# A change to a kernel

A Trainium2 kernel in Tile for eight cores. Each change is traced through the code before it is run; then its result is given, and at the end why.

## The inputs

From the reference program:

~~~python
D_MODEL = 2048
BATCH = 1
SEQ = 256
DEPTH = 1
CHUNK = 64
EPS = 1e-6
M_WIDTH = D_MODEL // 2
M_HEADS = 4
M_HEAD_DIM = M_WIDTH // M_HEADS
CONV_WIDTH = 4
S_WIDTH = D_MODEL // 4
S_GROUP = 16
S_GROUPS = S_WIDTH // S_GROUP
S_STATE = 64
STEP_MIN = 1e-3
STEP_MAX = 1e-1
N_BRANCH = 2
IN_COLS = 2 * M_WIDTH + S_WIDTH + N_BRANCH * D_MODEL
FFN_HIDDEN = ((-(-8 * D_MODEL // 3) + 255) // 256) * 256
kernel_name = 'hybrid_mlstm_s5_gated_block'
_first_inputs = setup_float32
_narrow_inputs = setup_float32
~~~

The reference program's inputs, by name, type and shape, before any split over the cores:

~~~text
x: bfloat16 [1, 256, 2048]
norm_mix_g: bfloat16 [1, 2048]
w_in: bfloat16 [1, 2048, 6656]
conv_w: bfloat16 [1, 4, 1024]
conv_b: bfloat16 [1, 1024]
w_q: bfloat16 [1, 4, 256, 256]
w_k: bfloat16 [1, 4, 256, 256]
w_v: bfloat16 [1, 4, 256, 256]
w_if: bfloat16 [1, 3072, 8]
b_if: bfloat16 [1, 8]
mh_norm_g: bfloat16 [1, 1024]
skip: bfloat16 [1, 1024]
w_up_m: bfloat16 [1, 1024, 2048]
s5_a_re: bfloat16 [1, 32, 64]
s5_a_im: bfloat16 [1, 32, 64]
s5_log_step: bfloat16 [1, 32]
s5_b_re: bfloat16 [1, 32, 64, 16]
s5_b_im: bfloat16 [1, 32, 64, 16]
s5_c_re: bfloat16 [1, 32, 16, 64]
s5_c_im: bfloat16 [1, 32, 16, 64]
s5_d: bfloat16 [1, 512]
w_glu: bfloat16 [1, 512, 512]
b_glu: bfloat16 [1, 512]
w_up_s: bfloat16 [1, 512, 2048]
b_gate: bfloat16 [1, 4096]
w_out: bfloat16 [1, 2048, 2048]
norm_ffn_g: bfloat16 [1, 2048]
w_ffn_gate: bfloat16 [1, 2048, 5632]
w_ffn_up: bfloat16 [1, 2048, 5632]
w_ffn_down: bfloat16 [1, 5632, 2048]
norm_final_g: bfloat16 [2048]
~~~

## The kernel

This version passes the check below. Parts that the changes do not touch are left out, as marked.

~~~python
import math
import numpy as np
import ml_dtypes
import concourse.bass as bass
from concourse import mybir
from concourse.libnrt import PhysicalAddress, logical_to_physical_core_id
from concourse.replica_groups import get_dma_mask_from_physical
BF = mybir.dt.bfloat16
F32 = mybir.dt.float32
AF = mybir.ActivationFunctionType
OP = mybir.AluOpType
ALL8 = ("core_a", "core_b", "hbm")
HEAD = ("core_a", "core_b")
EPS = 1e-6
MAGIC = 12582912.0
def input_shard_spec():
    return {
        "conv_w": (None, None, HEAD),
        "conv_b": (None, HEAD),
        "w_q": (None, HEAD, None, None),
        "w_k": (None, HEAD, None, None),
        "w_v": (None, HEAD, None, None),
# ... lines 23 to 39 left out
def _consts():
# ... lines 41 to 49 left out
    sel2 = (p[:, None] // 8 == p[None, :] // 8).astype(np.float64)
    cf = np.stack([p, 7 + 8 * q, 8 * q + r], axis=1)
    pc = np.zeros((8, 128, 2))
    for c in range(8):
# ... lines 54 to 57 left out
    f = np.float32
    return cb.astype(ml_dtypes.bfloat16), cf.astype(f), sel2.astype(f), pc.astype(f)
def kernel(tc, ins, outs):
    nc = tc.nc
    out = outs[0]
    V, S, G, T, SP = nc.vector, nc.scalar, nc.gpsimd, nc.tensor, nc.sync
# ... lines 64 to 67 left out
    dpc = nc.inline_tensor(npc, name="pc_tab")
    pid = SP.partition_id()
    par = pid % 2
    hd = pid // 2
    SYNC = mybir.DependencyInfo(mybir.DependencyClass.Sync, mybir.DependencyReason.DATA)
    with (
# ... lines 74 to 79 left out
    ):
        places = {
            "xs": (pra, 0), "wx": (pra, 8), "xT": (pra, 16), "wg0": (pra, 24), "wg1": (pra, 32), "wop": (pra, 40), "wu": (pra, 44),
            "bu": (pra, 0), "y1": (pra, 2), "y2": (pra, 4), "zz": (pra, 6),
            "lf": (pra, 8), "Fc": (pra, 9), "av": (pra, 10), "Mx": (pra, 11), "e2": (pra, 12), "zt": (pra, 13), "om": (pra, 14), "skx": (pra, 15),
# ... lines 85 to 91 left out
        def sb(shape, dt, name):
            if name in places:
                p, o = places[name]
                return p.tile(shape, dt, name=name, tag=name, offset=o * 1024)
            return pool.tile(shape, dt, name=name)
        def tp(shape, dt, tag):
            return tmp.tile(shape, dt, name=tag, tag=tag)
        cnt = [0]
        def ps(shape, dt=F32):
            cnt[0] += 1
            return psp.tile(shape, dt, name="ps%d" % cnt[0], tag="b")
        def ld(out, in_, eng=None, after=None):
            d = (eng or SP).dma_start(out=out, in_=in_)
            if after is not None:
                tc.add_manual_dep(d.ins, after.ins.name, SYNC, reason="order of loads")
            return d
        with tc.manual_schedule():
# ... lines 109 to 117 left out
            rE = sb([128, 8, 256], BF, "rE")
            rO = [sb([128, 8, 256], BF, "rO%d" % j) for j in range(2)]
            xs = sb([128, 2, 2048], BF, "xs")
            xv = ins["x"][0].rearrange("(tt p) d -> p tt d", p=128)
            cb = sb([128, 384], BF, "cb")
            cf = sb([128, 3], F32, "cf")
            pc = sb([128, 2], F32, "pc")
            gmix = sb([128, 16], BF, "gmix")
# ... lines 126 to 133 left out
            W = ins["w_in"][0].rearrange("(p k) c -> p k c", k=16)
            wx = sb([128, 16, 128], BF, "wx")
            wu = sb([128, 16, 64], BF, "wu")
            wop = sb([128, 16, 128], BF, "wop")
            wg = [sb([128, 16, 256], BF, "wg%d" % b) for b in range(2)]
            xT = sb([128, 16, 256], BF, "xT")
            for tt in range(2):
                for i in range(2):
# ... lines 142 to 144 left out
            ld(gmix[:], ins["norm_mix_g"][0].rearrange("(p k) -> p k", k=16), S)
            ld(cf[:], dcf[:], S)
            ld(prA[0:8, :], ins["conv_w"][0].rearrange("j (c p) -> (j c) p", p=128), G)
            ld(prS[0:2, :], ins["s5_a_re"][0].rearrange("(j q) p -> j (q p)", j=2), G)
            ld(prS[2:4, :], ins["s5_a_im"][0].rearrange("(j q) p -> j (q p)", j=2), G)
            ld(prA[8:10, :], ins["conv_b"][0].rearrange("(c p) -> c p", p=128), G)
            lsv = ins["s5_log_step"][0].rearrange("(j q) -> q j", q=2)
            for q in range(2):
                ld(ls[64 * q:64 * q + 64, :], lsv[q:q + 1, :].to_broadcast([64, 2]), G)
            for ri, nm in enumerate(("s5_b_re", "s5_b_im")):
                ld(sB[:, ri, :, :], ins[nm][0].rearrange("(j q) p c -> (q p) j c", j=2), G)
            for ri, nm in enumerate(("s5_c_re", "s5_c_im")):
                ld(sC[:, ri, :], ins[nm][0].rearrange("g c p -> (g c) p"), G)
            for i in range(2):
                ld(wx[:, 8 * i:8 * i + 8, :], W[:, 8 * i:8 * i + 8, bass.ds(pid * 128, 128)])
            ld(wu[:], W[:, :, bass.ds(2048 + pid * 64, 64)])
            ld(cb[:, 128:384], dcb[:, 128:384])
            wq = sb([128, 2, 256], BF, "wq")
            wk = sb([128, 2, 256], BF, "wk")
            wv = sb([128, 2, 256], BF, "wv")
            wif = sb([128, 5, 8], BF, "wif")
            ld(wq[:], ins["w_q"][0, 0].rearrange("(c p) e -> p c e", p=128))
            WIF = ins["w_if"][0]
            ld(wif[:, 0:2, :], WIF[bass.ds(hd * 256, 256), :].rearrange("(c p) g -> p c g", p=128))
            ld(wif[:, 2:4, :], WIF[bass.ds(hd * 256 + 1024, 256), :].rearrange("(c p) g -> p c g", p=128))
            ld(wif[:, 4, :], WIF[bass.ds(pid * 128 + 2048, 128), :])
            ld(bifr[:], ins["b_if"][0].rearrange("(g o) -> g o", o=1))
            ld(wop[:, 0:8, :], W[:, 0:8, bass.ds(1024 + pid * 128, 128)])
            ld(wk[:], ins["w_k"][0, 0].rearrange("(c p) e -> p c e", p=128))
            wvv = ins["w_v"][0, 0].rearrange("(c p) e -> p c e", p=128)
            ld(wv[:, :, 0:128], wvv[:, :, bass.ds(par * 128, 128)])
            ld(wv[:, :, 128:256], wvv[:, :, bass.ds(128 - par * 128, 128)])
            bgv = ins["b_gate"][0].rearrange("(b d) -> b d", b=2)
            for b in range(2):
                ld(prB[2 + 2 * b:4 + 2 * b, :], bgv[b, bass.ds(pid * 256, 256)].rearrange("(c p) -> c p", p=128))
            wglu = sb([128, 4, 512], BF, "wglu")
            wum = sb([128, 8, 256], BF, "wum")
            wus = sb([128, 4, 256], BF, "wus")
            xo = sb([128, 2, 256], BF, "xo")
            ident = cb[:, 0:128]
            maskc = cb[:, 128:384].rearrange("p (s j c) -> p s j c", s=2, j=2)
            negI = sb([128, 128], BF, "negI")
            ones = sb([128, 128], BF, "ones")
            mask = sb([128, 384], BF, "mask")
            wide = sb([128, 256], BF, "wide")
            selres = sb([128, 128], BF, "selres")
            iota = sb([128, 256], F32, "iota")
            sel2 = sb([128, 128], F32, "sel2")
            cc_cm = tc.collective(replica_groups=[list(range(8))],
                                  shared_outs=[t[:] for t in (rG, rS, rM, *rMg, rX, rQ, rR, *rD, rE, *rO)], sems=21)
            with cc_cm as cc:
                sems = iter(cc.sems)
                def exch(dst, src, dst_tile, **kw):
                    sem = next(sems)
                    inc = cc.remote_dma_broadcast_einops(dst, src, remote_sem=sem, **kw)
                    cc.wait_inc(sem, inc, acquire=[dst_tile[:]])
# ... lines 201 to 219 left out
                V.memset(ones[:], 1.0)
                V.tensor_tensor_scan(out=iota[:], data0=onec[:].to_broadcast([128, 256]), data1=onec[:].to_broadcast([128, 256]), initial=-1.0,
                                     op0=OP.mult, op1=OP.add)
                def warm(n):
                    pw_ = ps([128, 512])
                    for _ in range(n):
                        T.matmul(pw_[:, 0:256], lhsT=wz[:, 0:128], rhs=wz[:, 0:256], start=True, stop=True)
# ... lines 227 to 249 left out
                def sumsq(eng, tt, slot, o, n):
                    jk = sb([128, 1024], BF, "jk%d" % jkn[0])
                    jkn[0] += 1
                    xa = xs[:, tt, o:o + n]
                    if eng is S:
                        S.activation(jk[:, 0:n], xa, AF.Square, accum_out=ss[:, tt, slot:slot + 1])
                    else:
                        V.scalar_tensor_tensor(out=jk[:, 0:n], in0=xa, scalar=1.0, in1=xa, op0=OP.mult, op1=OP.mult, accum_out=ss[:, tt, slot:slot + 1])
                def radd(tt):
                    V.tensor_reduce(out=sst[:, tt:tt + 1], in_=ss[:, tt, :], axis=mybir.AxisListType.X, op=OP.add)
                def rnorm(tt):
                    S.activation(r1[:, tt:tt + 1], sst[:, tt:tt + 1], AF.Ln, scale=1.0 / 2048, bias=epst[:])
                    S.activation(r1[:, tt:tt + 1], r1[:, tt:tt + 1], AF.Exp, scale=-0.5)
                def mkdg(tt):
                    V.tensor_scalar(out=dg[:, tt, :], in0=ident, scalar1=r1[:, tt:tt + 1], scalar2=None, op0=OP.mult)
                xsv = xs[:].rearrange("p tt (q k) -> p tt k q", k=16)
                ptb = {}
                def xpose(tt, b):
                    pt = ps([128, 4, 128])
                    for kk in range(4):
                        T.matmul(pt[:, kk, :], lhsT=xsv[:, tt, 4 * b + kk, :], rhs=dg[:, tt, :], start=True, stop=True)
                    ptb[tt, b] = pt
                def evac_dve(tt, b):
                    V.tensor_tensor(out=xT[:, 4 * b:4 * b + 4, tt * 128:tt * 128 + 128], in0=ptb[tt, b][:],
                                    in1=gmf[:, 4 * b:4 * b + 4].unsqueeze(2).to_broadcast([128, 4, 128]), op=OP.mult)
                def evac_act(tt, b):
                    for kk in range(4):
                        k = 4 * b + kk
                        S.activation(xT[:, k, tt * 128:tt * 128 + 128], ptb[tt, b][:, kk, :], AF.Copy, scale=gmf[:, k:k + 1])
                sumsq(S, 0, 0, 0, 1024)
                sumsq(S, 0, 1, 1024, 512)
# ... lines 281 to 289 left out
                for b in range(4):
                    xpose(0, b)
                    if b == 1:
                        pA = ps([128, 14], BF)
                        T.transpose(pA[:, 0:10], prA[:], ident[0:10, 0:10])
                        T.transpose(pA[:, 10:14], prS[:], ident[0:4, 0:4])
                warm(2)
                V.tensor_copy(pcA[:], pA[:])
# ... lines 298 to 306 left out
                evac_dve(0, 3)
                G.tensor_tensor(out=rho[:], in0=are, in1=step[:], op=OP.mult)
                G.tensor_tensor(out=turn[:], in0=aim, in1=step[:], op=OP.mult)
                G.tensor_scalar(out=turn[:], in0=turn[:], scalar1=1.0 / (2 * math.pi), scalar2=None, op0=OP.mult)
                G.tensor_tensor(out=ph[:], in0=iota[:].unsqueeze(1).to_broadcast([128, 2, 256]),
                                in1=turn[:].unsqueeze(2).to_broadcast([128, 2, 256]), op=OP.mult)
                G.tensor_tensor(out=l2[:], in0=are, in1=are, op=OP.mult)
                G.tensor_tensor(out=l3[:], in0=aim, in1=aim, op=OP.mult)
                G.tensor_tensor(out=l2[:], in0=l2[:], in1=l3[:], op=OP.add)
                G.tensor_tensor(out=diag[:], in0=ident.unsqueeze(1).to_broadcast([128, 8, 128]),
                                in1=pcAb[:].unsqueeze(2).to_broadcast([128, 8, 128]), op=OP.mult)
                evac_act(1, 0)
                evac_dve(1, 1)
                S.activation(mag[:], rho[:], AF.Exp)
                evac_act(1, 2)
                evac_dve(1, 3)
                S.preload_act_table_set("silu_and_others")
                warm(4)
                V.tensor_scalar(out=rd[:], in0=ph[:], scalar1=MAGIC, scalar2=MAGIC, op0=OP.add, op1=OP.subtract)
                V.tensor_tensor(out=ph[:], in0=ph[:], in1=rd[:], op=OP.subtract)
                V.reciprocal(l2[:], l2[:])
                V.tensor_scalar(out=mask[:, 0:256], in0=iota[:], scalar1=cf[:, 0:1], scalar2=None, op0=OP.is_ge)
                V.tensor_copy(mask[:, 256:384], mask[:, 0:128])
                V.tensor_scalar(out=negI[:], in0=ident, scalar1=-1.0, scalar2=None, op0=OP.mult)
                V.tensor_scalar(out=wide[:], in0=iota[:], scalar1=cf[:, 1:2], scalar2=None, op0=OP.is_equal)
                V.tensor_scalar(out=selres[:], in0=iota[:, 0:128], scalar1=cf[:, 2:3], scalar2=None, op0=OP.is_equal)
                toks = [slice(0, 128), slice(128, 256)]
                def proj(dst, w, c0, cn, ks=range(16), tok=slice(0, 256)):
                    for k in ks:
                        T.matmul(dst, lhsT=w[:, k, c0:c0 + cn], rhs=xT[:, k, tok], start=(k == 0), stop=(k == 15))
                pxm = ps([128, 256])
                proj(pxm[:], wx, 0, 128)
                xmo = sb([128, 256], BF, "xmo")
                i_xmo = S.activation(xmo[:], pxm[:], AF.Copy)
                exch(rE[:], xmo[:], rE, repeat="R p f -> S p R f")
                ld(wop[:, 8:16, :], W[:, 8:16, bass.ds(1024 + pid * 128, 128)], after=i_xmo)
                ld(prB[0:1, :], ins["mh_norm_g"][:, :])
                ld(prB[1:2, :], ins["skip"][:, :])
                ld(prB[6:8, :], ins["norm_ffn_g"][0].rearrange("(c p) -> c p", p=128))
                ld(prB[8:12, :], ins["b_glu"][0].rearrange("(c p) -> c p", p=128))
                ld(s5d[:], ins["s5_d"][0].rearrange("(p o) -> p o", o=1))
                ld(pc[:], dpc[bass.ds(pid, 1), :, :].rearrange("o p f -> (o p) f"))
                def load_gate(b, k0, k1, after=None):
                    return ld(wg[b][:, k0:k1, :], W[:, k0:k1, bass.ds(2560 + b * 2048 + pid * 256, 256)], after=after)
                load_gate(1, 0, 8)
                load_gate(1, 8, 16)
                pu = ps([64, 256])
                proj(pu[:], wu, 0, 64)
                po = ps([128, 256])
                proj(po[:], wop, 0, 128, range(8))
                uT = sb([64, 256], BF, "uT")
                S.activation(s1[:], ph[:, :, 1], AF.Sin, scale=6.283185)
                S.activation(rd[:], ph[:], AF.Abs)
                S.activation(c1[:], rd[:, :, 1], AF.Sin, scale=-6.283185, bias=hpi[:])
                S.activation(sn[:], ph[:], AF.Sin, scale=6.283185)
                S.activation(cs[:], rd[:], AF.Sin, scale=-6.283185, bias=hpi[:])
                S.activation(uT[:], pu[:], AF.Copy)
                abr = sb([128, 2], F32, "abr")
                abi = sb([128, 2], F32, "abi")
                cfr = sb([128, 2], F32, "cfr")
                cfi = sb([128, 2], F32, "cfi")
                t1 = sb([128, 2], F32, "t1")
                t2 = sb([128, 2], F32, "t2")
                V.tensor_tensor(out=abi[:], in0=mag[:], in1=s1[:], op=OP.mult)
                V.tensor_tensor(out=abr[:], in0=mag[:], in1=c1[:], op=OP.mult)
                V.tensor_scalar(out=abr[:], in0=abr[:], scalar1=-1.0, scalar2=None, op0=OP.add)
                V.tensor_tensor(out=t1[:], in0=abi[:], in1=aim, op=OP.mult)
                V.tensor_tensor(out=cfi[:], in0=abi[:], in1=are, op=OP.mult)
                V.tensor_tensor(out=cfr[:], in0=abr[:], in1=are, op=OP.mult)
                V.tensor_tensor(out=t2[:], in0=abr[:], in1=aim, op=OP.mult)
                V.tensor_tensor(out=cfr[:], in0=cfr[:], in1=t1[:], op=OP.add)
                V.tensor_tensor(out=cfi[:], in0=cfi[:], in1=t2[:], op=OP.subtract)
                V.tensor_tensor(out=cfr[:], in0=cfr[:], in1=l2[:], op=OP.mult)
                V.tensor_tensor(out=cfi[:], in0=cfi[:], in1=l2[:], op=OP.mult)
                cfrb = cfr[:].unsqueeze(2).to_broadcast([128, 2, 16])
                cfib = cfi[:].unsqueeze(2).to_broadcast([128, 2, 16])
                bb = sb([128, 2, 2, 16], F32, "bb")
                u1 = sb([128, 2, 2, 16], F32, "u1")
                for ri in range(2):
                    V.tensor_tensor(out=bb[:, :, ri, :], in0=sB[:, ri, :, :], in1=cfrb, op=OP.mult)
                    V.tensor_tensor(out=u1[:, :, ri, :], in0=sB[:, 1 - ri, :, :], in1=cfib, op=OP.mult)
                V.tensor_copy(xm[:, :, 4:260], rE[:, bass.ds(pair, 2), :])
                V.tensor_tensor(out=bb[:, :, 0, :], in0=bb[:, :, 0, :], in1=u1[:, :, 0, :], op=OP.subtract)
                V.tensor_tensor(out=bb[:, :, 1, :], in0=bb[:, :, 1, :], in1=u1[:, :, 1, :], op=OP.add)
                Z = sb([128, 2, 2, 64], BF, "Z")
                sC2 = sb([64, 2, 2, 64], BF, "sC2")
                G.tensor_copy(sC2[:], sC[:].unsqueeze(2).to_broadcast([64, 2, 2, 64]))
                G.tensor_copy(xo[:], xs[:, :, bass.ds(pidG * 256, 256)])
                pcg = sb([64, 256], BF, "pcg")
                for i in range(2):
                    G.tensor_copy(pcg[:, 128 * i:128 * i + 128], pc[0:64, i:i + 1].to_broadcast([64, 128]))
                for j in range(2):
                    V.tensor_tensor(out=Z[:, j, :, :].rearrange("p r (g c) -> p r g c", c=16),
                                    in0=bb[:, j, :, :].unsqueeze(2).to_broadcast([128, 2, 4, 16]),
                                    in1=maskc[:, 0, j, :].rearrange("p (g c) -> p g c", c=16).unsqueeze(1).to_broadcast([128, 2, 4, 16]),
                                    op=OP.mult)
                xmt = xm[:, :, 4:260]
                xc = sb([128, 2, 256], BF, "xc")
                for c in range(2):
                    pv = ps([128, 256])
                    for jj in range(4):
                        T.matmul(pv[:], lhsT=diag[:, 2 * jj + c, :], rhs=xm[:, c, 1 + jj:257 + jj], start=(jj == 0), stop=(jj == 3))
                    S.activation(xc[:, c, :], pv[:], AF.Silu, bias=pcA[:, 8 + c:9 + c])
                BT = sb([64, 2, 2, 128], BF, "BT")
                pz = ps([64, 2, 2, 128], BF)
                for j in range(2):
                    for ri in range(2):
                        T.transpose(pz[:, j, ri, :], Z[:, j, ri, :], ident)
                V.tensor_copy(BT[:], pz[:])
                CT = sb([128, 3, 2, 64], BF, "CT")
                pct = ps([128, 2, 64], BF)
                for ri in range(2):
                    T.transpose(pct[:, ri, :], sC2[:, ri, :, :].rearrange("p a b -> p (a b)"), ident[0:64, 0:64])
                V.tensor_tensor(out=CT[:, 0:2, :, :], in0=pct[:, 0, :].unsqueeze(1).unsqueeze(1).to_broadcast([128, 2, 2, 64]), in1=maskc, op=OP.mult)
                V.tensor_tensor(out=CT[:, 2, :, :], in0=pct[:, 1, :].unsqueeze(1).to_broadcast([128, 2, 64]), in1=maskc[:, 1, :, :], op=OP.mult)
# ... lines 422 to 429 left out
                pk = [ps([128, 256]) for _ in range(2)]
                for w, dsts in ((wq, (pq[:, 0, :], pq[:, 1, :])), (wk, (pk[0][:], pk[1][:]))):
                    for e in range(2):
                        for c in range(2):
                            T.matmul(dsts[e], lhsT=w[:, c, e * 128:e * 128 + 128], rhs=xc[:, c, :], start=(c == 0), stop=(c == 1))
                V.tensor_copy(qT[:], pq[:])
                for e in range(2):
                    S.activation(kT[:, e, :], pk[e][:], AF.Copy, scale=0.0625)
                vT = sb([128, 256], BF, "vT")
                pvt = ps([128, 256])
                for c in range(2):
                    T.matmul(pvt[:], lhsT=wv[:, c, 0:128], rhs=xmt[:, c, :], start=(c == 0), stop=(c == 1))
                S.activation(vT[:], pvt[:], AF.Copy)
                bu = sb([128, 2, 2, 256], BF, "bu")
                pbs = [None, None]
                def drive(j):
                    pbs[j] = ps([128, 2, 256])
                    for ri in range(2):
                        T.matmul(pbs[j][:, ri, :], lhsT=BT[:, j, ri, :], rhs=uT[:], start=True, stop=True)
                    S.activation(bu[:, j, :, :], pbs[j][:], AF.Copy)
                drive(0)
                pg = ps([8, 256])
# ... lines 452 to 455 left out
                S.activation(gp[:, 0, :], pg[:], AF.Identity, bias=bif8[:])
                drive(1)
                zz = sb([128, 2, 2, 256], BF, "zz")
                y1 = sb([128, 2, 2, 256], BF, "y1")
                y2 = sb([128, 2, 2, 256], BF, "y2")
                csb = [cs[:, j, :].unsqueeze(1).to_broadcast([128, 2, 256]) for j in range(2)]
                snb = [sn[:, j, :].unsqueeze(1).to_broadcast([128, 2, 256]) for j in range(2)]
                V.tensor_tensor(out=y1[:, 0, :, :], in0=bu[:, 0, :, :], in1=csb[0], op=OP.mult)
                i_gp = V.scalar_tensor_tensor(out=gp[:, 1, :], in0=pg[:], scalar=bif8[:], in1=gp[:, 0, :], op0=OP.add, op1=OP.subtract)
                exch(rG[:].rearrange_multi_partition("(r g) i t -> r g i t", g=8), gp[:], rG, repeat="R g i t -> S R g i t")
                V.tensor_tensor(out=y2[:, 0, :, :], in0=bu[:, 0, :, :], in1=snb[0], op=OP.mult)
                load_gate(0, 0, 8, after=i_gp)
                load_gate(0, 8, 16)
                ld(wus[:], ins["w_up_s"][0].rearrange("(r p) c -> p r c", p=128))
                ld(wglu[:], ins["w_glu"][0].rearrange("(r p) c -> p r c", p=128))
                ld(wum[:], ins["w_up_m"][0].rearrange("(r p) c -> p r c", p=128))
                wout = sb([128, 8, 2, 256], BF, "wout")
                WO = ins["w_out"][0].rearrange("(r j p) c -> p r j c", j=2, p=128)
                ld(wout[:, :, 0, :], WO[:, :, 0, :])
                pB = ps([128, 12], BF)
                T.transpose(pB[:], prB[:], ident[0:12, 0:12])
                G.memset(rO[1][:], 0.0)
                pcB = sb([128, 12], F32, "pcB")
                pcH = sb([128, 12], F32, "pcH")
                S.activation(pcB[:], pB[:], AF.Copy)
                G.tensor_scalar(out=pcH[:], in0=pcB[:], scalar1=0.5, scalar2=None, op0=OP.mult)
                s5f = sb([64, 1], F32, "s5f")
                G.tensor_copy(s5f[:], s5d[:])
                proj(po[:], wop, 0, 128, range(8, 14))
                to = sb([128, 256], F32, "to")
                V.tensor_tensor(out=y1[:, 1, :, :], in0=bu[:, 1, :, :], in1=csb[1], op=OP.mult)
                V.tensor_tensor(out=y2[:, 1, :, :], in0=bu[:, 1, :, :], in1=snb[1], op=OP.mult)
                pzr = [None, None]
                def zrot(j):
                    pr_ = ps([128, 2, 256])
                    T.matmul(pr_[:, 0, :], lhsT=ident, rhs=y1[:, j, 0, :], start=True, stop=False)
                    T.matmul(pr_[:, 0, :], lhsT=ident, rhs=y2[:, j, 1, :], start=False, stop=True)
                    T.matmul(pr_[:, 1, :], lhsT=ident, rhs=y1[:, j, 1, :], start=True, stop=False)
                    T.matmul(pr_[:, 1, :], lhsT=negI[:], rhs=y2[:, j, 0, :], start=False, stop=True)
                    pzr[j] = pr_
                zrot(0)
                pif = [None, None]
                def gsum(i):
                    pif[i] = ps([128, 256])
                    for part in range(2):
                        T.matmul(pif[i][:], lhsT=pcg[:, 128 * i:128 * i + 128], rhs=rG[:, part, :], start=(part == 0), stop=(part == 1))
                gsum(1)
                lf = sb([128, 256], F32, "lf")
                S.activation(lf[:], pif[1][:], AF.Abs)
                S.activation(lf[:], lf[:], AF.Exp, scale=-1.0)
                S.activation(lf[:], lf[:], AF.Ln, bias=1.0)
                z1 = sb([128, 2, 256], F32, "z1")
                G.tensor_tensor(out=z1[:, 0, :], in0=y1[:, 1, 0, :], in1=y2[:, 1, 1, :], op=OP.add)
                G.tensor_tensor(out=z1[:, 1, :], in0=y1[:, 1, 1, :], in1=y2[:, 1, 0, :], op=OP.subtract)
                pzr[1] = z1
                proj(po[:], wop, 0, 128, range(14, 16))
                gsum(0)
                skx = sb([128, 256], F32, "skx")
                qa = sb([128, 256], F32, "qa")
                pg1 = [ps([128, 256]), None]
                proj(pg1[0][:], wg[1], 0, 128, range(4))
                proj(pg1[0][:], wg[1], 0, 128, range(4, 8))
                psc = ps([128, 384])
                for e in range(2):
                    T.matmul(psc[:, 0:256], lhsT=kT[:, e, 0:128], rhs=qT[:, e, :], start=(e == 0), stop=(e == 1))
                for e in range(2):
                    T.matmul(psc[:, 256:384], lhsT=kT[:, e, 128:256], rhs=qT[:, e, 128:256], start=(e == 0), stop=(e == 1))
                vs = sb([128, 2, 256], BF, "vs")
                pvs = ps([128, 2, 256])
                for t in range(2):
                    for c in range(2):
                        T.matmul(pvs[:, t, :], lhsT=xmt[:, c, t * 128:t * 128 + 128], rhs=wv[:, c, :], start=(c == 0), stop=(c == 1))
                def scan(j, ri):
                    mb = mag[:, j:j + 1].to_broadcast([128, 256])
                    V.tensor_tensor_scan(out=zz[:, j, ri, :], data0=mb, data1=pzr[j][:, ri, :], initial=0.0, op0=OP.mult, op1=OP.add)
                scan(0, 0)
                scan(0, 1)
# ... lines 533 to 537 left out
                V.scalar_tensor_tensor(out=lf[:], in0=pif[1][:], scalar=0.0, in1=lf[:], op0=OP.min, op1=OP.subtract)
                S.activation(to[:], po[:], AF.Relu, bias=forty[:])
                S.activation(to[:], to[:], AF.Exp, scale=-1.0, bias=forty[:])
                S.activation(to[:], to[:], AF.Ln, bias=1.0)
                S.activation(vs[:], pvs[:], AF.Copy)
                S.activation(to[:], to[:], AF.Exp, scale=-1.0)
                scan(1, 1)
                proj(pg1[0][:], wg[1], 0, 128, range(8, 16))
                pg0 = [ps([128, 256]), None]
                proj(pg0[0][:], wg[0], 0, 128, range(7))
                scm = sb([128, 384], F32, "scm")
                Fc = sb([128, 256], F32, "Fc")
# ... lines 550 to 553 left out
                for t in range(2):
                    jk2 = tp([128, 128], F32, "jk2")
                    V.scalar_tensor_tensor(out=jk2[:], in0=av[:, t * 128:t * 128 + 128], scalar=1.0, in1=ident, op0=OP.mult, op1=OP.mult,
                                           accum_out=ac[:, t:t + 1])
                Mx = sb([128, 256], F32, "Mx")
# ... lines 559 to 567 left out
                T.matmul(py[:], lhsT=CT[:, 2, 1, :], rhs=y2[:, 1, 0, :], start=False, stop=True)
                V.tensor_tensor(out=scm[:], in0=psc[:], in1=mask[:], op=OP.mult)
                dd0 = sb([128, 384], F32, "dd0")
                S.activation(dd0[:, 0:256], Mx[:], AF.Exp, scale=-1.0, bias=ac[:, 0:1])
# ... lines 572 to 575 left out
                def gate(b, c):
                    S.activation(gt[b][:, c, :], (pg0, pg1)[b][c][:], AF.Tanh, scale=0.5, bias=pcH[:, 2 + 2 * b + c:3 + 2 * b + c])
# ... lines 578 to 580 left out
                sc = sb([128, 384], BF, "sc")
                G.tensor_scalar(out=skx[:], in0=xc[:, bass.ds(parG, 1), :].rearrange("p o t -> p (o t)"), scalar1=pcB[:, 1:2], scalar2=None, op0=OP.mult)
                G.tensor_tensor(out=skx[:], in0=to[:], in1=skx[:], op=OP.mult)
                S.activation(e2[:], e2[:], AF.Exp, scale=-2.0, bias=lne[:])
                V.scalar_tensor_tensor(out=sc[:], in0=dd0[:], scalar=1.0, in1=scm[:], op0=OP.min, op1=OP.mult)
                V.scalar_tensor_tensor(out=ys[:], in0=uT[:], scalar=s5f[:], in1=py[:], op0=OP.mult, op1=OP.add)
                S.activation(yw[:], ys[:], AF.Square, scale=math.sqrt(0.044715))
                V.scalar_tensor_tensor(out=yw[:], in0=yw[:], scalar=1.0, in1=ys[:], op0=OP.add, op1=OP.mult)
                V.tensor_scalar(out=yw[:], in0=yw[:], scalar1=-26.0, scalar2=None, op0=OP.max)
                proj(pg0[0][:], wg[0], 0, 128, range(7, 12))
                pn = [ps([128, 256]) for _ in range(2)]
                pd = ps([128, 256])
# ... lines 593 to 600 left out
                S.activation(yw[:], yw[:], AF.Exp, scale=-1.5957691216)
                proj(pg0[0][:], wg[0], 0, 128, range(12, 16))
                pss = ps([128, 256])
                for e in (1, 0):
                    T.matmul(pss[:], lhsT=ones[:], rhs=sq[:, e, :], start=(e == 1), stop=(e == 0))
                pg1[1] = ps([128, 256])
                proj(pg1[1][:], wg[1], 128, 128, range(2))
                V.scalar_tensor_tensor(out=zt[:], in0=e2[:], scalar=1e17, in1=zt[:], op0=OP.min, op1=OP.max)
                V.scalar_tensor_tensor(out=zt[:], in0=pss[:], scalar=1.0 / 256, in1=zt[:], op0=OP.mult, op1=OP.add)
# ... lines 610 to 623 left out
                gate(0, 0)
                proj(pg1[1][:], wg[1], 128, 128, range(2, 16))
                gate(1, 1)
                yr = sb([128, 4, 256], BF, "yr")
# ... lines 628 to 631 left out
                for c in range(2):
                    for tt in range(2):
                        T.transpose(pxo[:, c, tt * 128:tt * 128 + 128], xo[:, tt, c * 128:c * 128 + 128], ident)
                xoT = sb([128, 2, 256], BF, "xoT")
                xog = sb([128, 2, 256], F32, "xog")
# ... lines 637 to 639 left out
                pgh = [ps([128, 128]) for _ in range(2)]
                proj(pgh[0][:], wg[0], 128, 128, range(16), toks[0])
                proj(pgh[1][:], wg[0], 128, 128, range(4), toks[1])
                WG = ins["w_ffn_gate"][0].rearrange("(r j p) c -> p r j c", j=2, p=128)
                WU = ins["w_ffn_up"][0].rearrange("(r j p) c -> p r j c", j=2, p=128)
                wf = [None, None]
                def load_f(j, i, g, after=None):
                    if wf[j] is None:
                        wf[j] = sb([128, 8, 1408], BF, "wf%d" % j)
                    ld(wf[j][:, 2 * i:2 * i + 2, 704 * g:704 * g + 704], (WU if g else WG)[:, 2 * i:2 * i + 2, j, :], after=after)
                ld(wout[:, :, 1, :], WO[:, :, 1, :], after=i_om)
                load_f(0, 0, 0)
                load_f(0, 0, 1)
# ... lines 653 to 660 left out
                for t, tok in enumerate(toks):
                    if t == 1:
                        proj(pgh[1][:], wg[0], 128, 128, range(4, 16), tok)
                    S.activation(gt[0][:, 1, tok], pgh[t][:], AF.Tanh, scale=0.5, bias=pcH[:, 3:4])
                    mg = sb([128, 2, 128], BF, "mg%d" % t)
# ... lines 666 to 679 left out
                    exch(rMg[t][:], mg[:], rMg[t], repeat="R p c f -> S p R c f")
                load_f(0, 1, 0, after=i_mg)
                warm(8)
                x1 = sb([128, 2, 256], BF, "x1")
# ... lines 684 to 704 left out
                def ffn_mm(i, j, rs=range(8), t=None):
                    tok = slice(0, 256) if t is None else toks[t]
                    for gu, o in ((None, 640),) if i == 5 else ((0, i * 128), (1, 768 + i * 128)):
                        dst = pf[5][:, tok] if i == 5 else pf[i][:, gu, tok]
                        for r in rs:
                            rhs = rX[:, :, r, j, :] if t is None else rX[:, t, r, j, :]
                            T.matmul(dst, lhsT=wf[j][:, r, o:o + 128], rhs=rhs, start=(j == 0 and r == 0 and gu != 1 and t == 0),
                                     stop=(j == 1 and r == 7 and gu != 0))
                load_f(0, 1, 1, after=i_xgs[0])
                load_f(0, 2, 0, after=i_x1)
                load_f(0, 2, 1)
                load_f(0, 3, 0)
# ... lines 717 to 726 left out
                for c in range(2):
                    for tt in range(2):
                        T.transpose(pxr[:, tt, c * 128:c * 128 + 128], x1[:, c, tt * 128:tt * 128 + 128], ident)
                pq2 = ps([128, 256])
                for c in range(2):
# ... lines 732 to 738 left out
                exch(rR[:].rearrange_multi_partition("(r q) tt f -> r q tt f", q=16), xr[:], rR,
                     rearrange="R (S q) tt f -> S R q tt f")
                load_f(1, 1, 1, after=i_xr)
                for i in (2, 3):
                    load_f(1, i, 0)
                    load_f(1, i, 1)
                WD = ins["w_ffn_down"][0]
                wfd = []
                for i in range(5):
                    wfd.append(sb([128, 2048], BF, "wfd%d" % i))
                    ld(wfd[i][:], WD[bass.ds(pid * 704 + i * 128, 128), :])
                wfd5 = sb([128, 4, 256], BF, "wfd5")
                wfd6 = sb([64, 512], BF, "wfd6")
                for o, pp in ((0, pid), (64, hd * 2 + (1 - par))):
                    ld(wfd5[o:o + 64, :, :], WD[bass.ds(pp * 704 + 640, 64), :].rearrange("p (f b) -> p f b", f=4)[:, :, bass.ds(par * 256, 256)])
                ld(wfd6[:], WD[bass.ds(pid * 704 + 640, 64), 1536:2048])
                ld(sel2[:], ds2[:])
                gf = sb([128, 256], BF, "gf")
# ... lines 757 to 774 left out
                for i in (5, 0, 1, 2, 3, 4):
# ... lines 776 to 792 left out
                    if i < 5:
                        V.tensor_tensor(out=hT[:, i, :], in0=ga[:, i, :], in1=ub[:, i, :], op=OP.mult)
                V.tensor_copy(hT[64:128, 5, :], rS[:, bass.ds(mate, 1), :].rearrange("p o f -> p (o f)"))
                S.preload_act_table_set("natural_log_exp_and_others")
                ov = out[0].rearrange("(tt r q) (e f) -> tt q e r f", tt=2, r=8, e=8)
# ... lines 798 to 800 left out
                def down_mm(part, k, js=(0, 1, 2, 3, 5, 4)):
# ... lines 802 to 809 left out
                    for h, pdn in enumerate(pds[part, k]):
                        for i in js:
# ... lines 812 to 816 left out
                            else:
                                T.matmul(pdn[:, bass.ds(parT * 256, 256)], lhsT=hT[:, 5, tok], rhs=wfd5[:, fc, :], start=False, stop=False)
                def down_out(part, k):
                    db, pd_ = dbs[part], pds[part, k]
                    if part == 4:
                        S.activation(db[:, k, cols[0]], pd_[0][:], AF.Copy)
                        r = V.tensor_copy(db[:, k, cols[1]], pd_[1][:])
                    elif k == 0:
                        r = V.tensor_copy(db[:, k, :], pd_[0][:])
                    else:
                        r = S.activation(db[:, k, :], pd_[0][:], AF.Copy)
                    if k == len(dparts[part][1]) - 1:
                        exch(rD[part][:].rearrange_multi_partition("(r q) k f -> r q k f", q=16), db[:], rD[part],
                             rearrange="R (S q) k f -> S R q k f")
                    return r
                def gather(tt, fcs):
                    if tt not in pz2:
                        pz2[tt] = ps([128, 256])
                        T.matmul(pz2[tt][:], lhsT=selres[:], rhs=rR[:, tt, :], start=True, stop=False)
                    for part, (t, fs) in enumerate(dparts):
                        for k, fc in enumerate(fs):
                            if t == tt and fc in fcs:
                                for h in range(2):
                                    e = 2 * fc + h
                                    T.matmul(pz2[tt][:], lhsT=wide[:, 7 - e:135 - e], rhs=rD[part][:, k, cols[h]], start=False, stop=(e == 7))
                def stats(tt):
                    s3[tt] = sb([128, 1], F32, "s3%d" % tt)
                    jkf = sb([128, 256], F32, "jkf%d" % tt)
                    zg[tt] = sb([128, 256], F32, "zg%d" % tt)
                    S.activation(jkf[:], pz2[tt][:], AF.Square, accum_out=s3[tt][:])
                    V.tensor_tensor(out=zg[tt][:], in0=pz2[tt][:], in1=gf[:], op=OP.mult)
                def scale(tt):
                    ps3 = ps([128, 1])
                    T.matmul(ps3[:], lhsT=sel2[:], rhs=s3[tt][:], start=True, stop=True)
                    r3[tt] = sb([128, 1], F32, "r3%d" % tt)
                    S.activation(r3[tt][:], ps3[:], AF.Ln, scale=1.0 / 2048, bias=epst[:])
                    S.activation(r3[tt][:], r3[tt][:], AF.Exp, scale=-0.5)
                ob = [sb([128, 256], BF, "ob%d" % j) for j in range(2)]
                def emit(tt):
                    V.tensor_scalar(out=ob[tt][:], in0=zg[tt][:], scalar1=r3[tt][:], scalar2=None, op0=OP.mult)
                def store(eng, tt, j):
                    return eng.dma_start(out=ov[tt].rearrange("q e r f -> (q e) r f")[64 * j:64 * j + 64], in_=rO[tt][64 * j:64 * j + 64, :, :])
                for part in range(2):
                    for k in range(2):
# ... lines 861 to 875 left out
                emit(0)
                exch(rO[0][:], ob[0][:], rO[0], repeat="R p f -> S p R f")
                down_out(3, 0)
                down_mm(4, 0)
                i_db = down_out(4, 0)
                for j in range(2):
                    st = store(SP, 0, j)
                    tc.add_manual_dep(st.ins, i_db.ins.name, SYNC, reason="order of stores")
# ... lines 884 to 889 left out
                for arm in tc.SwitchCoreId([mybir.EngineType.Pool], n=512):
# ... lines 891 to 893 left out
                    for j in range(4):
                        cc.remote_dma(rO[1][quarters[j], arm.logical % 8, :], ob[1][quarters[j], :], remote_sem=rsem[j], pid=pa.pnc, routing_id=pa.rid,
                                      dma_engine_mask=get_dma_mask_from_physical(arm.pa.phys, to_phys))
                    if arm.logical == first:
                        total = sum(get_dma_mask_from_physical(logical_to_physical_core_id(first + r, arm.node_id_4), to_phys).bit_count() for r in range(8))
                        for j in range(4):
                            cc.wait_inc(rsem[j], total, acquire=[rO[1][quarters[j], :, :]])
                for j in range(4):
                    dst = ov[1].rearrange("q e r f -> (q e) r f")[quarters[j]]
                    (SP if j % 2 == 0 else S).dma_start(out=dst, in_=rO[1][quarters[j], :, :])
~~~

## The check

Each version is built for the chip and then run in the instruction-level simulator with its race detector on. The run must end, and the outputs must be finite and agree with the reference within bounds. A version can fail by a data race, a semaphore race, a deadlock, NaN or inf, wrong values, a read of memory that it has not written, or a refusal by the build. The simulator fills memory that was never written with NaN and refuses most reads of bytes that still belong to an earlier tile. Tile gives a tile its slot at its first write; tiles of one tag take their slots in the order in which the code first writes them, while other ready work may be reordered; a deadlock over slots is found when the kernel is built.

## Change 1, to the kernel above

~~~diff
--- before.py
+++ after.py
@@ -163,17 +163,12 @@
             wk = sb([128, 2, 256], BF, "wk")
             wv = sb([128, 2, 256], BF, "wv")
             wif = sb([128, 5, 8], BF, "wif")
-            ld(wq[:], ins["w_q"][0, 0].rearrange("(c p) e -> p c e", p=128))
             WIF = ins["w_if"][0]
             ld(wif[:, 0:2, :], WIF[bass.ds(hd * 256, 256), :].rearrange("(c p) g -> p c g", p=128))
             ld(wif[:, 2:4, :], WIF[bass.ds(hd * 256 + 1024, 256), :].rearrange("(c p) g -> p c g", p=128))
             ld(wif[:, 4, :], WIF[bass.ds(pid * 128 + 2048, 128), :])
             ld(bifr[:], ins["b_if"][0].rearrange("(g o) -> g o", o=1))
-            ld(wop[:, 0:8, :], W[:, 0:8, bass.ds(1024 + pid * 128, 128)])
-            ld(wk[:], ins["w_k"][0, 0].rearrange("(c p) e -> p c e", p=128))
-            wvv = ins["w_v"][0, 0].rearrange("(c p) e -> p c e", p=128)
-            ld(wv[:, :, 0:128], wvv[:, :, bass.ds(par * 128, 128)])
-            ld(wv[:, :, 128:256], wvv[:, :, bass.ds(128 - par * 128, 128)])
+            ld(wop[:, 0:12, :], W[:, 0:12, bass.ds(1024 + pid * 128, 128)])
             bgv = ins["b_gate"][0].rearrange("(b d) -> b d", b=2)
             for b in range(2):
                 ld(prB[2 + 2 * b:4 + 2 * b, :], bgv[b, bass.ds(pid * 256, 256)].rearrange("(c p) -> c p", p=128))
@@ -325,11 +320,6 @@
                 V.tensor_scalar(out=rd[:], in0=ph[:], scalar1=MAGIC, scalar2=MAGIC, op0=OP.add, op1=OP.subtract)
                 V.tensor_tensor(out=ph[:], in0=ph[:], in1=rd[:], op=OP.subtract)
                 V.reciprocal(l2[:], l2[:])
-                V.tensor_scalar(out=mask[:, 0:256], in0=iota[:], scalar1=cf[:, 0:1], scalar2=None, op0=OP.is_ge)
-                V.tensor_copy(mask[:, 256:384], mask[:, 0:128])
-                V.tensor_scalar(out=negI[:], in0=ident, scalar1=-1.0, scalar2=None, op0=OP.mult)
-                V.tensor_scalar(out=wide[:], in0=iota[:], scalar1=cf[:, 1:2], scalar2=None, op0=OP.is_equal)
-                V.tensor_scalar(out=selres[:], in0=iota[:, 0:128], scalar1=cf[:, 2:3], scalar2=None, op0=OP.is_equal)
                 toks = [slice(0, 128), slice(128, 256)]
                 def proj(dst, w, c0, cn, ks=range(16), tok=slice(0, 256)):
                     for k in ks:
@@ -337,9 +327,14 @@
                 pxm = ps([128, 256])
                 proj(pxm[:], wx, 0, 128)
                 xmo = sb([128, 256], BF, "xmo")
-                i_xmo = S.activation(xmo[:], pxm[:], AF.Copy)
+                i_xmo = V.tensor_copy(xmo[:], pxm[:])
                 exch(rE[:], xmo[:], rE, repeat="R p f -> S p R f")
-                ld(wop[:, 8:16, :], W[:, 8:16, bass.ds(1024 + pid * 128, 128)], after=i_xmo)
+                ld(wq[:], ins["w_q"][0, 0].rearrange("(c p) e -> p c e", p=128), after=i_xmo)
+                ld(wk[:], ins["w_k"][0, 0].rearrange("(c p) e -> p c e", p=128))
+                wvv = ins["w_v"][0, 0].rearrange("(c p) e -> p c e", p=128)
+                ld(wv[:, :, 0:128], wvv[:, :, bass.ds(par * 128, 128)])
+                ld(wv[:, :, 128:256], wvv[:, :, bass.ds(128 - par * 128, 128)])
+                ld(wop[:, 12:16, :], W[:, 12:16, bass.ds(1024 + pid * 128, 128)])
                 ld(prB[0:1, :], ins["mh_norm_g"][:, :])
                 ld(prB[1:2, :], ins["skip"][:, :])
                 ld(prB[6:8, :], ins["norm_ffn_g"][0].rearrange("(c p) -> c p", p=128))
@@ -350,17 +345,29 @@
                     return ld(wg[b][:, k0:k1, :], W[:, k0:k1, bass.ds(2560 + b * 2048 + pid * 256, 256)], after=after)
                 load_gate(1, 0, 8)
                 load_gate(1, 8, 16)
-                pu = ps([64, 256])
-                proj(pu[:], wu, 0, 64)
+                V.tensor_scalar(out=mask[:, 0:256], in0=iota[:], scalar1=cf[:, 0:1], scalar2=None, op0=OP.is_ge)
+                V.tensor_copy(mask[:, 256:384], mask[:, 0:128])
+                V.tensor_scalar(out=negI[:], in0=ident, scalar1=-1.0, scalar2=None, op0=OP.mult)
+                V.tensor_scalar(out=wide[:], in0=iota[:], scalar1=cf[:, 1:2], scalar2=None, op0=OP.is_equal)
+                V.tensor_scalar(out=selres[:], in0=iota[:, 0:128], scalar1=cf[:, 2:3], scalar2=None, op0=OP.is_equal)
+                pu = ps([128, 2, 64])
+                for tt in range(2):
+                    for k in range(16):
+                        T.matmul(pu[:, tt, :], lhsT=xT[:, k, tt * 128:tt * 128 + 128], rhs=wu[:, k, :], start=(k == 0), stop=(k == 15))
                 po = ps([128, 256])
-                proj(po[:], wop, 0, 128, range(8))
+                proj(po[:], wop, 0, 128, range(12))
+                us = sb([128, 2, 64], BF, "us")
+                puT = ps([64, 256], BF)
+                for tt in range(2):
+                    T.transpose(puT[:, tt * 128:tt * 128 + 128], us[:, tt, :], ident)
                 uT = sb([64, 256], BF, "uT")
                 S.activation(s1[:], ph[:, :, 1], AF.Sin, scale=6.283185)
                 S.activation(rd[:], ph[:], AF.Abs)
                 S.activation(c1[:], rd[:, :, 1], AF.Sin, scale=-6.283185, bias=hpi[:])
+                S.activation(us[:], pu[:], AF.Copy)
                 S.activation(sn[:], ph[:], AF.Sin, scale=6.283185)
                 S.activation(cs[:], rd[:], AF.Sin, scale=-6.283185, bias=hpi[:])
-                S.activation(uT[:], pu[:], AF.Copy)
+                S.activation(uT[:], puT[:], AF.Copy)
                 abr = sb([128, 2], F32, "abr")
                 abi = sb([128, 2], F32, "abi")
                 cfr = sb([128, 2], F32, "cfr")
@@ -395,6 +402,7 @@
                 pcg = sb([64, 256], BF, "pcg")
                 for i in range(2):
                     G.tensor_copy(pcg[:, 128 * i:128 * i + 128], pc[0:64, i:i + 1].to_broadcast([64, 128]))
+                G.memset(rO[1][:], 0.0)
                 for j in range(2):
                     V.tensor_tensor(out=Z[:, j, :, :].rearrange("p r (g c) -> p r g c", c=16),
                                     in0=bb[:, j, :, :].unsqueeze(2).to_broadcast([128, 2, 4, 16]),
@@ -474,14 +482,13 @@
                 ld(wout[:, :, 0, :], WO[:, :, 0, :])
                 pB = ps([128, 12], BF)
                 T.transpose(pB[:], prB[:], ident[0:12, 0:12])
-                G.memset(rO[1][:], 0.0)
                 pcB = sb([128, 12], F32, "pcB")
                 pcH = sb([128, 12], F32, "pcH")
                 S.activation(pcB[:], pB[:], AF.Copy)
                 G.tensor_scalar(out=pcH[:], in0=pcB[:], scalar1=0.5, scalar2=None, op0=OP.mult)
                 s5f = sb([64, 1], F32, "s5f")
                 G.tensor_copy(s5f[:], s5d[:])
-                proj(po[:], wop, 0, 128, range(8, 14))
+                proj(po[:], wop, 0, 128, range(12, 16))
                 to = sb([128, 256], F32, "to")
                 V.tensor_tensor(out=y1[:, 1, :, :], in0=bu[:, 1, :, :], in1=csb[1], op=OP.mult)
                 V.tensor_tensor(out=y2[:, 1, :, :], in0=bu[:, 1, :, :], in1=snb[1], op=OP.mult)
@@ -508,7 +515,6 @@
                 G.tensor_tensor(out=z1[:, 0, :], in0=y1[:, 1, 0, :], in1=y2[:, 1, 1, :], op=OP.add)
                 G.tensor_tensor(out=z1[:, 1, :], in0=y1[:, 1, 1, :], in1=y2[:, 1, 0, :], op=OP.subtract)
                 pzr[1] = z1
-                proj(po[:], wop, 0, 128, range(14, 16))
                 gsum(0)
                 skx = sb([128, 256], F32, "skx")
                 qa = sb([128, 256], F32, "qa")
~~~

### Trace

1. Hunks in the diff's order.
- Loads before the projections: the `wq`, `wk`, `wv` loads leave this place; the first `wop` load grows from rows 0:8 to 0:12.
- Vector block before `proj`: the five instructions that write `mask`, `negI`, `wide`, `selres` leave.
- `xmo`: the evacuation of `pxm` goes from `S.activation` to `V.tensor_copy`; `wq`, `wk`, `wv` and `wop[:, 12:16, :]` are loaded on SP behind it.
- The five Vector instructions return after `load_gate(1, 8, 16)`. `pu` changes from [64, 256] to [128, 2, 64] with operands swapped. `po` takes `range(12)`. New are `us` (SBUF, BF) and `puT` (PSUM tag "b", BF). Two transposes read `us`; a Scalar copy writes `us`; the `uT` copy now reads `puT`.
- `G.memset(rO[1][:], 0.0)` moves up to follow the `pcg` copies.
- Later `po` work becomes `range(12, 16)` where 8..13 was, and the `range(14, 16)` call goes.

2. The `wop` rows. Loads cover 0:12 and 12:16, which is 16 rows. Contraction steps are 0..11, then 12..15, again 16. `start` is true at k=0 only and `stop` at k=15 only. Does step k=12 read rows before their load? `ld(wop[:, 12:16, :], ...)` is traced well ahead of `proj(po[:], wop, 0, 128, range(12, 16))`, so a tracked writer exists. The `to` read of `po` comes after both. This closes.

3. The moved weight loads. First reader of `wq` and `wk` is the loop `for w, dsts in ((wq, ...), (wk, ...))`, which follows the convolution. First printed reader of `wv` is `pvt`. All four loads are traced ahead of those. `wvv` is also defined ahead of its two uses, and `ins["w_q"]` needs no other name. Only the `wq` load carries `after=i_xmo`; the others stand behind it on SP. Could `i_xmo` wait on one of them? `i_xmo` reads `pxm`, which needs `wx` and `xT` only, neither loaded by these. No cycle.

4. `i_xmo = V.tensor_copy(xmo[:], pxm[:])`. Source is one PSUM input of fp32, destination is SBUF BF. The Trainium skill states that VectorE reads PSUM and may take one tensor input from there. Legal. `i_xmo.ins` is used by `ld`; another `V.tensor_copy` result is already used for the same purpose in `down_out`, whose result supplies `i_db.ins`. `exch` reads `xmo` after its writer is traced.

5. The moved Vector constants. New position is after `load_gate(1, 8, 16)` and before the `abi` product. Who reads them first? `mask` is read in the `scm` product, `negI` in `zrot(0)`, `selres` and `wide` in `gather`. All are later in the text. Inputs `iota`, `cf`, `ident` are written earlier. Nothing printed between the old and new position reads any of the four. Closed.

6. The new `pu`. For tt=0, k=0: `lhsT=xT[:, 0, 0:128]` is [128, 128], `rhs=wu[:, 0, :]` is [128, 64]; the output is [128, 64], matching `pu[:, 0, :]`. Middle trip tt=0, k=8: neither start nor stop. Last trip tt=1, k=15: tokens 128..255, stop. The two groups share one bank: 2 × 64 × 4 = 512 bytes. Does the second start spoil the first? The skill's PSUM rule says `first_mm` clears bits and not data over the bank; group 0 has finished all 16 steps by then. Values stay. Next, orientation: tokens lie on partitions, so a transpose is needed to give `uT` [64, 256].

7. The transposes. `puT` is [64, 256] BF, 512 bytes, in one bank; `us[:, tt, :]` is [128, 64], giving [64, 128] at columns 0:128 and 128:256. Shapes and even runs fit. Output dtype equals input dtype. So the operands are legal.

8. Who writes `us` before its read? The traced order is: `us = sb([128, 2, 64], BF, "us")`; `puT = ps(...)`; `T.transpose(puT[:, tt * 128:tt * 128 + 128], us[:, tt, :], ident)` for tt=0 and tt=1; then `uT = sb(...)`, `s1`, `rd`, `c1`; and only then `S.activation(us[:], pu[:], AF.Copy)`. Is there another writer of `us` earlier? The name is new in this diff, and `sb` takes a plain tile from a pool without filling it. It has no visible memset or load. A left-out line cannot write a tile that does not exist until this line.

9. Could the dependency be recovered from the later write? Dependencies are tracked as instructions are traced, by access history. At the transposes the history of `us` is empty, so no wait on the Scalar copy arises. The Scalar copy comes later as a write after a read, so it must wait for both transposes. The edge therefore points the wrong way: transpose first, then copy. The enclosing `tc.manual_schedule()` supplies no edge from the copy to the transposes, and no `add_manual_dep` names either. Adding such an edge would not exist by accident.

10. The consequence. Each transpose reads 128 bytes per partition of `us` that nothing wrote, on every schedule. The slot is also given only at the first write, so at the read the tile holds no slot of its own. The simulator either meets NaN-filled bytes or bytes of an earlier tile. Downstream, `uT` would copy the transposed content, and `drive(0)` and `ys` would read it; that harm is later than the read itself.

11. The remaining places, briefly. `puT` adds one tile to tag "b", first written after `po` and before `pv`. `pu` is released after the `us` copy, `puT` after the `uT` copy; `po` stays open until `to`, as before. Does a slot cycle arise? The transposes do not wait on the Scalar copy of `us` under step 9, and the `us` and `uT` copies depend on no later PSUM tile in the printed lines. The count of slots is in a left-out line; no cycle is shown.

12. `G.memset(rO[1][:], 0.0)`. It still precedes every printed remote write to `rO[1]`, which stands in the `SwitchCoreId` block near the end. GpSimd writes SBUF only. Its neighbours, `pcg` copies and later `pcH`, touch other tiles. Where `rO[1]` lies is left out, so an overlap with other tiles is not judged. `us` adds 256 bytes per partition; the total cannot be formed from the printed lines.

13. Weighing. Every other hunk closes with a writer ahead of its reader. The single certain fault is the read of `us` in the two transposes ahead of its only write. It holds on every schedule and comes before any NaN in an output. Whether the build names it or the simulator meets it, the nature is a read of memory never written. The forecast is a failure by that read.

Verdict before the run: it reads memory that it has not written, or goes out of bounds (chance of passing: 3 in 100).

### Result

The version produced NaN or inf.

~~~text
concourse.bass_interp.WorkerFailure: Worker process crashed during simulation: 1 (exit code 1), 2 (exit code 1), 3 (exit code 1), 4 (exit code 1), 5 (exit code 1), 6 (exit code 1), 7 (exit code 1), 8 (exit code 1)
Worker 1 raised bass_rust.NonfiniteError: ps16_458 has 16384 nan elements, 100%
(The other workers' errors are in this exception's `raised`, and on stderr.)
~~~

## Trying a fix

Step 8 found this. The message's 16384 elements, 100% NaN, match 64 × 256, the whole of `puT`; that `ps16_458` is `puT` is likely, since left-out lines hide the tile count. The transposes must be traced after `S.activation(us[:], pu[:], AF.Copy)` and before the `uT` copy.

~~~diff
--- before.py
+++ after.py
@@ -359,6 +359,4 @@
                 us = sb([128, 2, 64], BF, "us")
                 puT = ps([64, 256], BF)
-                for tt in range(2):
-                    T.transpose(puT[:, tt * 128:tt * 128 + 128], us[:, tt, :], ident)
                 uT = sb([64, 256], BF, "uT")
                 S.activation(s1[:], ph[:, :, 1], AF.Sin, scale=6.283185)
@@ -366,4 +364,6 @@
                 S.activation(c1[:], rd[:, :, 1], AF.Sin, scale=-6.283185, bias=hpi[:])
                 S.activation(us[:], pu[:], AF.Copy)
+                for tt in range(2):
+                    T.transpose(puT[:, tt * 128:tt * 128 + 128], us[:, tt, :], ident)
                 S.activation(sn[:], ph[:], AF.Sin, scale=6.283185)
                 S.activation(cs[:], rd[:], AF.Sin, scale=-6.283185, bias=hpi[:])
~~~

The Scalar copy now writes `us` before the transposes in the trace, so each waits for it, and the `uT` copy waits for both. TensorE's own order is unchanged, so tag "b" keeps its order of first writes. The new wait reaches only `pu` and the earlier Scalar work, which shows no cycle. What remains is a fault that the NaN hid, such as the place of `rO[1]` under the moved memset. Chance of passing: 87 in 100.

The patched version passed the check.

The run confirms that the traced order of the `us` copy and the transposes was the fault, and it shows no second one; the patched version was not run on a chip. The patch cures the fault and keeps every part of the change. The message's count alone does not single out `puT`, since `pu` has 128 × 2 × 64 = 16384 elements too; the patched run is what bears out the order as the cause. The forecast's "reaches only `pu` and the earlier Scalar work" is too narrow: `s1` and `rd` wait for Vector's `ph`. Placing the `us` copy before `s1` would free the transposes from that work.

## Why change 1 failed

The rule that decides the case is Tile's: dependencies follow the order in which the code traces instructions. A read traced ahead of a tile's first write waits for no writer, and the write then waits for the read.

Before the change no staging tile stood here: `S.activation(uT[:], pu[:], AF.Copy)` was traced after `proj(pu[:], wu, 0, 64)`, its writer.

The tracing rule is described for Tile; the NaN fill is the checker's. A chip would also be harmed (not run): by the printed order the transposes consume old SBUF bytes, never this `pu`, and `uT` feeds `drive` and `ys`.

The trace in hindsight. Steps 8 and 9 decided the case and hold. The kind of report differs from the forecast: step 13 forecast "a failure by that read", while the run reported NaN in a PSUM tile.

Step 10 left open "either meets NaN-filled bytes or bytes of an earlier tile"; the result settles it as NaN. It also said that the unwritten tile "holds no slot of its own", yet the kernel was built and simulated. Step 11 said that the `us` copy depends on no later PSUM tile, which overlooks step 9: that copy waits for the transposes, and they write `puT`, a tile allocated after `pu`. No deadlock was reported.

The 128 bytes of each `us` slice (64 × 2), the 512 bytes of `puT` and the 256 bytes of `us` recount correctly. Steps 11 and 12 left the slot count and the place of `rO[1]` open because of left-out lines; the patched version keeps those changes and passed.

To carry over. When a change adds a staging tile, check that the copy filling it is traced before every instruction that reads it; a copy written later orders itself behind the read.
